# A change to a kernel

A Trainium2 kernel in Tile. Each change is traced through the code before it is run; then its result is given, and at the end why.

## The inputs

From the reference program:

~~~python
D_MODEL = 1024
BATCH = 1
SEQ = 1024
DEPTH = 1
N_MIXERS = 2
EPS = 1e-6
PLE_DIM = 256
SSD_EXPAND = 2
SSD_D_INNER = SSD_EXPAND * D_MODEL
SSD_HEAD_DIM = 64
SSD_N_HEADS = SSD_D_INNER // SSD_HEAD_DIM
SSD_N_GROUPS = 4
SSD_D_STATE = 128
SSD_CONV = 4
SSD_CHUNK = 128
SSD_CONV_DIM = SSD_D_INNER + 2 * SSD_N_GROUPS * SSD_D_STATE
SSD_IN_DIM = SSD_D_INNER + SSD_CONV_DIM + SSD_N_HEADS
SB_HEAD_DIM = 128
SB_N_HEADS = D_MODEL // SB_HEAD_DIM
SB_Q_BLOCK = 128
MOE_GROUPS = 8
MOE_EXPERTS_PER_GROUP = 8
MOE_EXPERTS = MOE_GROUPS * MOE_EXPERTS_PER_GROUP
MOE_TOP_K = 2
MOE_D_FF = 512
MOE_ROW_BLOCK = 128
N_SSD_LAYERS = (DEPTH + N_MIXERS - 1) // N_MIXERS
N_SB_LAYERS = DEPTH // N_MIXERS
kernel_name = "hybrid_ssd_stickbreaking_hmoe"
~~~

The reference program's inputs, by name, type and shape:

~~~text
x: float32 [1, 1024, 1024]
p: float32 [1, 1, 1024, 256]
ssd_norm: float32 [1, 1024]
ssd_w_in: float32 [1, 1024, 5152]
ssd_conv_w: float32 [1, 4, 3072]
ssd_conv_b: float32 [1, 3072]
ssd_dt_bias: float32 [1, 32]
ssd_a_log: float32 [1, 32]
ssd_d: float32 [1, 32]
ssd_gnorm: float32 [1, 2048]
ssd_w_out: float32 [1, 2048, 1024]
sb_norm: float32 [0, 1024]
sb_w_qkv: float32 [0, 1024, 3072]
sb_w_o: float32 [0, 1024, 1024]
moe_norm: float32 [1, 1024]
moe_w_rg: float32 [1, 1024, 8]
moe_b_rg: float32 [1, 8]
moe_w_re: float32 [1, 1024, 64]
moe_b_re: float32 [1, 64]
moe_w_gate: float32 [1, 64, 1024, 512]
moe_w_up: float32 [1, 64, 1024, 512]
moe_w_down: float32 [1, 64, 512, 1024]
ple_norm: float32 [1, 1024]
ple_w_gate: float32 [1, 1024, 1024]
ple_b_gate: float32 [1, 1024]
ple_w_proj: float32 [1, 256, 1024]
final_norm: float32 [1024]
~~~

## The kernel

This version passes the check below. Parts that the changes do not touch are left out, as marked.

~~~python
import math
from contextlib import ExitStack
import concourse.bass as bass
import concourse.tile as tile
from concourse import mybir
F32 = mybir.dt.float32
F32R = mybir.dt.float32r
BF = mybir.dt.bfloat16
I32 = mybir.dt.int32
U32 = mybir.dt.uint32
AF = mybir.ActivationFunctionType
OP = mybir.AluOpType
PSUM = bass.MemoryType.PSUM
DRAM = bass.MemoryType.DRAM
T, D = 1024, 1024
DI, NH, HD, NG, NS, Q = 2048, 32, 64, 4, 128, 128
NCH = T // Q
KD = D // 128
HT, HC = T // 2, NCH // 2
EPS = 1e-6
NE, NGR, EPG, FF = 64, 8, 8, 512
CAP, GCAP = 64, 256
PD = 256
NOROW = 1.0e6
RING = 7
def bcast_rows(ap, n, off, width, extra=None):
    return bass.AP(tensor=ap.tensor, offset=ap.offset + off, ap=[[0, n]] + (extra or []) + [[1, width]])
def r_(ap):
    return ap.bitcast(F32)
class K:
# ... lines 31 to 33 left out
    def pool(self, name, bufs=1, space=None, stack=None, **kw):
        if space is not None:
            kw["space"] = space
        return (stack or self.ctx).enter_context(self.tc.tile_pool(name=name, bufs=bufs, **kw))
    def rsqrt(self, out, ssq, n, tmp):
        nc = self.nc
        a, s, r = tmp
        nc.vector.tensor_scalar(a, ssq, 1.0 / n, EPS, op0=OP.mult, op1=OP.add)
        nc.scalar.activation(s, a, AF.Sqrt)
        nc.vector.reciprocal(r, s)
        nc.vector.tensor_mul(s, r, r)
        nc.vector.tensor_mul(s, s, a)
        nc.vector.tensor_scalar(s, s, -0.5, 1.5, op0=OP.mult, op1=OP.add)
        nc.vector.tensor_mul(out, r, s)
    def split(self, dst_h, dst_l, src):
        self.nc.scalar.activation(dst_h, src, AF.Copy)
        self.nc.vector.tensor_sub(dst_l, src, r_(dst_h))
    def consts(self):
# ... lines 52 to 56 left out
        self.ident = c.tile([128, 128], F32, name="ident")
        nc.vector.tensor_scalar(self.ident, jp, 0.0, None, op0=OP.is_equal)
# ... lines 59 to 61 left out
        self.ones = c.tile([128, 1], F32, name="ones")
        nc.vector.memset(self.ones, 1.0)
# ... lines 64 to 66 left out
        self.tris = c.tile([128, 128], BF, name="tris")
        nc.vector.tensor_scalar(self.tris, jp, 0.0, None, op0=OP.is_gt)
# ... lines 69 to 81 stand in the diff
        dsk = vec.tile([128, 16], F32, name="dsk")
        db = vec.tile([128, NH], F32, name="db")
        al = vec.tile([128, NH], F32, name="al")
        wd = vec.tile([128, KD, NH], F32, name="wd")
        wdh = vec.tile([128, KD, NH], F32R, name="wdh")
        wdl = vec.tile([128, KD, NH], F32R, name="wdl")
# ... lines 88 to 96 stand in the diff
        xTp = self.pool("xT", 1, **kw)
        w_in = a["w_in"].rearrange("(k p) c -> p k c", p=128)
        nc.sync.dma_start(g_bc, bcast_rows(a["ssd_norm"], 128, 0, D))
        def small_loads():
            nc.sync.dma_start(wd, w_in[:, :, 2 * DI + 1024:2 * DI + 1024 + NH])
            for t_, n in ((convw, "convw"), (convb, "convb"), (gn, "gnorm"), (dsk, "dskip")):
                nc.scalar.dma_start(t_, a[n])
            nc.scalar.dma_start(db, bcast_rows(a["dt_bias"], 128, 0, NH))
            nc.scalar.dma_start(al, bcast_rows(a["a_log"], 128, 0, NH))
            nc.scalar.activation(al, al, AF.Exp)
            self.split(wdh, wdl, wd)
# ... lines 108 to 116 stand in the diff
                nc.scalar.activation(xs, xt, AF.Square, accum_out=ss)
# ... lines 118 to 140 stand in the diff
            sh = [128, HC, NH]
# ... lines 142 to 147 stand in the diff
            nc.scalar.activation(e, e, AF.Exp)
            nc.vector.tensor_scalar(s, e, 2.0, None, op0=OP.add)
            nc.vector.reciprocal(s, s)
            nc.vector.tensor_mul(s, s, e)
            nc.vector.tensor_mul(q, s, s)
            nc.vector.tensor_scalar(e, q, 2.0 / 17, 2.0 / 15, op0=OP.mult, op1=OP.add)
            for n in (13, 11, 9, 7, 5, 3, 1):
                nc.vector.tensor_mul(e, e, q)
                nc.vector.tensor_scalar(e, e, 2.0 / n, None, op0=OP.add)
# ... lines 157 to 172 stand in the diff
            for i, c in enumerate(c0):
                nc.sync.dma_start(w[:, :, i * n:(i + 1) * n], w_in[:, :, c:c + n])
            return w
        def proj(w, i, x):
            wh = wsp.tile([128, KD, 128], F32R, name="wh")
            wl = wsp.tile([128, KD, 128], F32R, name="wl")
            self.split(wh, wl, w[:, :, i * 128:(i + 1) * 128])
            ps = self.ps_mm.tile([128, 512], F32, name="mm")
            mm3(ps, wh, wl, x)
            return ps
        def conv_tile(hf, w, i, x, m):
            raw = rawp.tile([128, 3 + HT], F32, name="raw")
            if hf == 0:
                nc.gpsimd.memset(raw[:, 0:3], 0.0)
            else:
                nc.gpsimd.tensor_copy(raw[:, 0:3], carry[:, m])
            ps = proj(w, i, x)
            nc.scalar.activation(raw[:, 3:], ps, AF.Copy)
            if hf == 0:
                nc.gpsimd.tensor_copy(carry[:, m], raw[:, HT:HT + 3])
            o = xbcp.tile([128, HT], F32, name="xbc")
            nc.scalar.activation(o, raw[:, 3:], AF.Identity, scale=convw[:, m, 3:4], bias=convb[:, m:m + 1])
            for j in range(3):
                nc.vector.scalar_tensor_tensor(o, raw[:, j:j + HT], convw[:, m, j:j + 1], o,
                                               op0=OP.mult, op1=OP.add)
            nc.scalar.activation(o, o, AF.Silu)
            return o
        def z_tile(w, i, x):
# ... lines 201 to 227 stand in the diff
                pxf = px.rearrange("p h d -> p (h d)")
                for j in range(4):
                    nc.tensor.transpose(pxf[:, j * 128:(j + 1) * 128], xT[j][:, cs], self.ident)
# ... lines 231 to 258 stand in the diff
                    nc.tensor.matmul(o, lhsT=xc[:, h], rhs=ac[:, h], start=True, stop=(cg == 0))
                    if cg:
                        nc.tensor.matmul(o, lhsT=state[:, h], rhs=ec[:, h], start=False, stop=True)
                if not last:
                    pst = self.ps_y.tile([128, 8, HD], F32, name="pst")
                    nc.tensor.matmul(pst, lhsT=bt, rhs=xd, start=True, stop=True)
                    if cg:
# ... lines 266 to 273 stand in the diff
                for j in range(4):
                    nc.vector.tensor_mul(yz[:, j], yz[:, j], zT[j][:, cs])
                yzs.append(yz)
# ... lines 277 to 309 stand in the diff
        self.meta = dp.tile([NGR * GCAP, 8], F32, name="meta")
        cp = self.pool("rc", 1, stack=st, reuse_waits="tile")
        fill = cp.tile([128, 16, 8], F32, name="fill")
        nc.gpsimd.memset(fill, 0.0)
        nc.gpsimd.memset(fill[:, :, 0:1], NOROW)
        nc.gpsimd.memset(fill[:, :, 1:3], -1.0)
        nc.gpsimd.dma_start(self.meta.rearrange("(p s) m -> p s m", p=128), fill)
        wr = cp.tile([128, KD, 72], F32, name="wr")
        nc.scalar.dma_start(wr[:, :, 0:8], a["w_rg"].rearrange("(k p) c -> p k c", p=128))
        nc.scalar.dma_start(wr[:, :, 8:72], a["w_re"].rearrange("(k p) c -> p k c", p=128))
        mg = cp.tile([128, KD], F32, name="mg")
        nc.scalar.dma_start(mg, a["moe_norm_kp"])
        for k in range(KD):
            nc.vector.tensor_scalar(wr[:, k], wr[:, k], mg[:, k:k + 1], None, op0=OP.mult)
# ... lines 324 to 336 stand in the diff
                    w = wp.tile([128, 2, D], F32, name="w")
                    nc.sync.dma_start(w, wo[:, k:k + 2])
                wh = wp.tile([128, D], F32R, name="wh")
# ... lines 340 to 364 stand in the diff
        nc.vector.tensor_reduce(cm[:, 0:1], pc[:, 0:8], axis=mybir.AxisListType.X, op=OP.max)
        nc.vector.tensor_reduce(cm[:, 1:2], pc[:, 8:72], axis=mybir.AxisListType.X, op=OP.max)
        nc.vector.tensor_scalar(cm[:, 2:3], cm[:, 0:1], float(GCAP), None, op0=OP.is_gt)
        nc.vector.scalar_tensor_tensor(cm[:, 3:4], cm[:, 1:2], float(CAP), cm[:, 2:3], op0=OP.is_gt, op1=OP.max)
        nc.vector.tensor_copy(self.flag[:, 0:1], cm[:, 3:4])
    def route(self, t, h, rp, pr_p, wr, rb, macc):
        nc = self.nc
        X = mybir.AxisListType.X
        def tl(name, w, dt=F32):
            return rp.tile([128, w], dt, name=name)
        me = tl("me", 8)
        u = tl("u", D)
        ss = tl("ss", 1)
# ... lines 378 to 394 stand in the diff
        nc.vector.max_index(ix, mx, L[:, 0:8])
        gi = tl("gi", 1)
        nc.vector.tensor_copy(gi, ix[:, 0:1])
        nm = tl("nm", 1)
        nc.vector.tensor_scalar(nm, mx[:, 0:1], -1.0, None, op0=OP.mult)
        eg = tl("eg", 8)
        sg = tl("sg", 1)
# ... lines 402 to 407 stand in the diff
        em = rp.tile([128, NGR, EPG], F32, name="em")
        nc.vector.tensor_mul(em, L[:, 8:72].rearrange("p (g e) -> p g e", g=NGR),
                             og[:, :, None].to_broadcast([128, NGR, EPG]))
        es = tl("es", 8)
        nc.vector.tensor_reduce(es, em.rearrange("p g e -> p e g"), axis=X, op=OP.add)
# ... lines 413 to 427 left out
        nc.vector.tensor_scalar(g8, gi, float(EPG), None, op0=OP.mult)
        nc.vector.tensor_scalar(id_, ei, g8, None, op0=OP.add)
        oh = rp.tile([128, 2, NE], F32, name="oh")
        for k in range(2):
            nc.vector.tensor_scalar(oh[:, k], self.iota[:, 0:NE], id_[:, k:k + 1], None, op0=OP.is_equal)
        nc.vector.tensor_copy(M[:, 0:8], og)
        nc.vector.tensor_add(M[:, 8:72], oh[:, 0], oh[:, 1])
# ... lines 435 to 440 stand in the diff
            nc.tensor.matmul(pp, lhsT=self.onesb, rhs=macc, start=False, stop=True)
        nc.vector.tensor_add(macc, macc, M)
        pos = tl("pos", 4)
        scr = tl("scr", NE)
        nc.vector.scalar_tensor_tensor(scr[:, 0:8], og, 1.0, pp[:, 0:8], op0=OP.mult, op1=OP.mult,
                                       accum_out=pos[:, 0:1])
        for k in range(2):
            nc.vector.scalar_tensor_tensor(scr, oh[:, k], 1.0, pp[:, 8:72], op0=OP.mult, op1=OP.mult,
                                           accum_out=pos[:, 1 + k:2 + k])
        nc.vector.scalar_tensor_tensor(me[:, 1:3], ei, float(CAP), pos[:, 1:3], op0=OP.mult, op1=OP.add)
# ... lines 451 to 454 left out
        nc.vector.tensor_scalar(de[:, 0:1], pos[:, 0:1], float(GCAP), NOROW, op0=OP.is_ge, op1=OP.mult)
        nc.vector.scalar_tensor_tensor(de[:, 1:2], gi, float(GCAP), pos[:, 0:1], op0=OP.mult, op1=OP.add)
        di = tl("di", 1, I32)
# ... lines 458 to 466 stand in the diff
        nc.scalar.dma_start(wpp, a["ple_w_proj"].rearrange("(k p) c -> p k c", p=128))
        pn = cp.tile([128, KD], F32, name="pn")
        nc.scalar.dma_start(pn, a["ple_norm_kp"])
        bg = cp.tile([128, D], F32, name="bg")
        nc.scalar.dma_start(bg, bcast_rows(a["ple_b_gate"], 128, 0, D))
        fn = cp.tile([128, D], F32, name="fn")
        nc.scalar.dma_start(fn, bcast_rows(a["final_norm"], 128, 0, D))
        mgp = cp.tile([128, KD], F32, name="mgp")
        nc.scalar.dma_start(mgp, a["moe_norm_pk"])
        for k in range(KD):
            nc.gpsimd.tensor_scalar(wpg[:, k], wpg[:, k], pn[:, k:k + 1], 1.0, op0=OP.mult, op1=OP.mult)
# ... lines 478 to 484 stand in the diff
            nc.gpsimd.memset(hg, 0.0)
            self.hgs.append(hg)
# ... lines 487 to 493 stand in the diff
        hgs, pgs, ring = self.hgs, self.pgs, self.ring
        kw = dict(stack=sa, reuse_waits="tile")
        gp = self.pool("gp", 1, **kw)
        wk = self.pool("wk2", 1, **kw)
        ps1 = self.pool("psb", 1, PSUM, sa, reuse_waits="tile")
        ps2 = self.pool("psc", 2, PSUM, sa, reuse_waits="tile")
# ... lines 500 to 502 left out
        def half(src, e, k0, n):
            w = ring.tile([128, 2048], F32, name="w")
            w3 = w.rearrange("p (k f) -> p k f", k=n)
# ... lines 506 to 516 stand in the diff
                nc.gpsimd.indirect_dma_start(out=hg[:, i], out_offset=None, in_=self.hd, in_offset=off,
                                             bounds_check=T - 1, oob_is_err=False)
                nc.gpsimd.indirect_dma_start(out=pg[:, i], out_offset=None, in_=a["p"], in_offset=off,
                                             bounds_check=T - 1, oob_is_err=False)
            G[g] = (m, ix, hg, pg)
        def prep(g):
            m, ix, hg, pg = G[g]
            S = gp.tile([128, 2, 512], F32R, name="S")
            ST = gp.tile([128, 2, 4, 128], F32R, name="ST", bufs=2)
# ... lines 526 to 535 stand in the diff
                nc.vector.tensor_scalar(s1, self.iota, m[:, i, 2:3], None, op0=OP.is_equal)
                nc.vector.tensor_add(S[:, i], s0, s1)
# ... lines 538 to 547 stand in the diff
                                     start=(i == 0), stop=(i == 1))
            nc.vector.tensor_copy(gw, pw)
            yield
            for k0 in range(0, KD, 2):
                uh, ul = [], []
                for i in range(2):
                    src = hg[:, i].rearrange("q (p k) -> q k p", k=KD)[:, k0:k0 + 2]
                    h_ = wk.tile([128, 2, 128], F32R, name="uh", bufs=4)
                    l_ = wk.tile([128, 2, 128], F32R, name="ul", bufs=4)
                    nc.scalar.activation(h_, src, AF.Copy, scale=m[:, i, 5:6])
                    nc.vector.scalar_tensor_tensor(l_, src, m[:, i, 5:6], r_(h_), op0=OP.mult, op1=OP.subtract)
                    uh.append(h_)
                    ul.append(l_)
                for k in range(2):
                    px = ps2.tile([128, 512], F32, name="pc")
                    for i in range(2):
                        nc.tensor.matmul(px, lhsT=uh[i][:, k], rhs=S[:, i], start=(i == 0), stop=False)
                        nc.tensor.matmul(px, lhsT=ul[i][:, k], rhs=S[:, i], start=False, stop=(i == 1))
                    nc.scalar.activation(XT[:, k0 + k], px, AF.Copy, scale=mgp[:, k0 + k:k0 + k + 1])
                yield
        def mm2(ps, xt, w, n, k0, K, cs=slice(None)):
# ... lines 569 to 576 left out
        def up(g, j, which):
            src, name = ((wg, "pgate"), (wu, "pup"))[which]
            e = g * EPG + 2 * j
            ps = ps1.tile([128, 512], F32, name=name)
# ... lines 581 to 597 left out
            pt = ps1.tile([128, 4, 128], F32, name="pt")
# ... lines 599 to 604 left out
        def down(g, j):
# ... lines 606 to 608 left out
            for k0 in (0, 2):
                w = [half(wd, e + b, k0, 2) for b in range(2)]
                for hf in range(2):
                    mm2(py[hf], lambda k, b: hT[:, k, 64 * b:64 * b + 64], w, 2, k0, 4,
                        slice(hf * 512, hf * 512 + 512))
                if k0 == 0:
                    yield
            for hf in range(2):
                cs = slice(hf * 512, hf * 512 + 512)
                yh = wk.tile([128, 512], F32R, name="yh")
                yl = wk.tile([128, 512], F32R, name="yl")
                self.split(yh, yl, py[hf])
                for i in range(2):
                    pc = ps2.tile([128, 512], F32, name="pc")
                    nc.tensor.matmul(pc, lhsT=ST[:, i, j], rhs=yh, start=True, stop=False)
                    nc.tensor.matmul(pc, lhsT=ST[:, i, j], rhs=yl, start=False, stop=True)
                    nc.vector.tensor_add(hg[:, i, cs], hg[:, i, cs], pc)
# ... lines 626 to 644 stand in the diff
            pT = wk.tile([128, 2, 128], F32, name="pT")
            nc.scalar.activation(pT, pt, AF.Copy)
            yield
            for hf in range(2):
                cs = slice(hf * 512, hf * 512 + 512)
                pq = psq.tile([128, 512], F32, name="pq")
                for k in range(KD):
                    nc.tensor.matmul(pq, lhsT=vT[:, k], rhs=wpg[:, k, cs], start=(k == 0), stop=(k == KD - 1))
                    if k % 2:
                        yield
                gt = wk.tile([128, 512], F32, name="gt")
                nc.vector.tensor_add(gt, pq, bg[:, cs])
# ... lines 657 to 669 left out
        def ple_g(g, i):
            m, ix, hg, pg = G[g][:4]
            return ple(hg[:, i], pg[:, i], lambda v: nc.gpsimd.indirect_dma_start(
                out=self.out, out_offset=bass.IndirectOffsetOnAxis(ap=ix[:, i:i + 1], axis=0), in_=v, in_offset=None,
                bounds_check=T - 1, oob_is_err=False))
        def chain(*gens):
            for x in gens:
                yield from x
        def steps(g):
            yield from up(g, 0, 0)
            yield from up(g, 0, 1)
            for j in range(1, 4):
                yield from up(g, j, 0)
                yield from down(g, j - 1)
# ... lines 684 to 700 stand in the diff
                next(nxt, None)
            for _ in nxt:
                pass
        for _ in chain(ple_g(NGR - 1, 0), ple_g(NGR - 1, 1)):
            pass
        sa.close()
        s2.close()
        self.general(ple, mgp)
    def all(self):
        self.consts()
        tail, sa = ExitStack(), ExitStack()
        ps = ExitStack()
# ... lines 713 to 725 stand in the diff
        tail.close()
    def general(self, ple, mgp):
        nc, tc, a = self.nc, self.tc, self.a
        over = nc.values_load(self.flag[:, 0:1], min_val=0, max_val=1)
        with tc.If(over != 0):
            st = ExitStack()
# ... lines 732 to 742 stand in the diff
                self.rsqrt(ss, ss, D, tmp)
                nc.vector.tensor_scalar(v, hs[:, t], ss, None, op0=OP.mult)
                vk = v.rearrange("q (p k) -> q k p", k=KD)
                for k in range(KD):
                    pt = ps2.tile([128, 128], F32, name="pc")
                    nc.tensor.transpose(pt, vk[:, k], self.ident)
# ... lines 749 to 755 stand in the diff
                    nc.sync.dma_start(w, a[n].rearrange("e (p k) f -> e p (k f)", k=r)[bass.ds(e, 1)]
                                      .rearrange("o p f -> (o p) f"))
                    ws.append(w.rearrange("p (k f) -> p k f", k=r))
                for t in range(8):
                    pg = ps.tile([128, 512], F32, name="fpg")
                    pu = ps.tile([128, 512], F32, name="fpu")
# ... lines 762 to 765 left out
                    sg = bp.tile([128, 512], F32, name="fsg")
# ... lines 767 to 769 left out
                    pt = ps2.tile([128, 4, 128], F32, name="pc")
# ... lines 771 to 774 left out
                    for hf in range(2):
                        cs = slice(hf * 512, hf * 512 + 512)
# ... lines 777 to 818 left out
~~~

## The check

Each version is built for the chip and then run in the instruction-level simulator with its race detector on. The run must end, and the outputs must be finite and agree with the reference within bounds. A version can fail by a data race, a semaphore race, a deadlock, NaN or inf, wrong values, a read of memory that it has not written, or a refusal by the build. The simulator fills memory that was never written with NaN and refuses most reads of bytes that still belong to an earlier tile. Tile gives a tile its slot at its first write; tiles of one tag take their slots in the order in which the code first writes them, while other ready work may be reordered; a deadlock over slots is found when the kernel is built.

## Change 1, to the kernel above

~~~diff
--- before.py
+++ after.py
@@ -69,13 +69,13 @@
         self.onesb = c.tile([128, 128], BF, name="onesb")
         nc.vector.memset(self.onesb, 1.0)
         self.flag = c.tile([1, 4], I32, name="flag")
-        self.gd = c.tile([128, 8, NE], F32, name="gd")
-    def ssd(self, st):
+    def ssd(self, left, right):
         nc, tc, a = self.nc, self.tc, self.a
         self.yn = self.pool("yn_d", space=DRAM).tile([DI, T], F32, name="yn")
         acd = self.pool("ac_d", space=DRAM).tile([NH, T], F32, name="acd")
-        kw = dict(stack=st, reuse_waits="tile")
-        vec = self.pool("vec", **kw)
+        kw = dict(stack=left, reuse_waits="tile")
+        kr = dict(stack=right, reuse_waits="tile", side="right")
+        vec = self.pool("vec", **kr)
         convw = vec.tile([128, 24, 4], F32, name="convw")
         convb = vec.tile([128, 24], F32, name="convb")
         gn = vec.tile([128, 16], F32, name="gn")
@@ -88,9 +88,9 @@
         g_bc = vec.tile([128, D], F32, name="g_bc")
         carry = vec.tile([128, 24, 3], F32, name="carry")
         stc = [vec.tile([128, 8, HD], F32, name=f"stc{g}") for g in range(NG)]
-        wk = self.pool("wk", 2, **kw)
-        xbcp = self.pool("xbc", 14, **kw)
-        zp = self.pool("zp", 8, **kw)
+        wk = self.pool("wk", 2, **kr)
+        xbcp = self.pool("xbc", 14, **kr)
+        zp = self.pool("zp", 8, **kr)
         rawp = self.pool("raw", 3, **kw)
         wraw = self.pool("wraw", 3, **kw)
         wsp = self.pool("wsp", 2, **kw)
@@ -108,9 +108,11 @@
         def x_half(hf):
             xh = xTp.tile([128, KD, HT], F32R, name="xh")
             xl = xTp.tile([128, KD, HT], F32R, name="xl")
-            for i in range(HC):
+            X[hf] = xh, xl
+            rows = []
+            def stats(i):
                 t = hf * HC + i
-                xt = wk.tile([128, D], F32, name="ac")
+                xt = wk.tile([128, D], F32, name="ac", bufs=3)
                 nc.sync.dma_start(xt, a["x"][t * 128:(t + 1) * 128, :])
                 xs = wk.tile([128, D], F32, name="ec")
                 ss = wk.tile([128, 1], F32, name="ss")
@@ -118,23 +120,32 @@
                 rs = wk.tile([128, 1], F32, name="rs1")
                 self.rsqrt(rs, ss, D, [wk.tile([128, 1], F32, name=f"tm{n}") for n in range(3)])
                 nc.vector.scalar_tensor_tensor(xs, xt, rs, g_bc, op0=OP.mult, op1=OP.mult)
+                rows.append(xs)
+            stats(0)
+            yield
+            stats(1)
+            yield
+            for i in range(HC):
                 ts = slice(i * 128, (i + 1) * 128)
                 for k0 in range(0, KD, 4):
                     pt = self.ps_tp.tile([128, 4, 128], F32, name="tp")
                     for k in range(4):
-                        nc.tensor.transpose(pt[:, k], xs[:, (k0 + k) * 128:(k0 + k + 1) * 128], self.ident)
+                        nc.tensor.transpose(pt[:, k], rows[i][:, (k0 + k) * 128:(k0 + k + 1) * 128], self.ident)
                     self.split(xh[:, k0:k0 + 4, ts], xl[:, k0:k0 + 4, ts], pt)
-            return xh, xl
+                if i + 2 < HC:
+                    stats(i + 2)
+                yield
         def mm3(ps, wh, wl, x):
             for k in range(KD):
                 nc.tensor.matmul(ps, lhsT=wh[:, k], rhs=x[0][:, k], start=(k == 0), stop=False)
                 nc.tensor.matmul(ps, lhsT=wh[:, k], rhs=x[1][:, k], start=False, stop=False)
                 nc.tensor.matmul(ps, lhsT=wl[:, k], rhs=x[0][:, k], start=False, stop=(k == KD - 1))
-        def step_sizes(hf, x):
+        def step_sizes(hf):
             dT = wk.tile([NH, HT], F32, name="dT", bufs=1)
             ps = self.ps_mm.tile([128, 512], F32, name="mm")
-            mm3(ps[:NH], wdh, wdl, x)
+            mm3(ps[:NH], wdh, wdl, X[hf])
             nc.scalar.activation(dT, ps[:NH], AF.Copy)
+            yield
             pt = self.ps_tp.tile([128, HC, NH], F32, name="tp")
             for c in range(HC):
                 nc.tensor.transpose(pt[:, c], dT[:, c * Q:(c + 1) * Q], self.ident[:NH, :NH])
@@ -142,6 +153,7 @@
             v, e, s, q = (wk.tile(sh, F32, name=n, bufs=1) for n in ("dv", "de", "ds", "dq"))
             dt_s = wk.tile(sh, F32, name="dt_s")
             acs = wk.tile(sh, F32, name="acs")
+            SZ[hf] = dt_s, acs
             nc.vector.tensor_add(v, pt, db[:, None, :].to_broadcast(sh))
             nc.vector.tensor_scalar(e, v, -1.0, None, op0=OP.mult)
             nc.vector.tensor_tensor(e, e, v, op=OP.min)
@@ -157,16 +169,18 @@
             nc.vector.tensor_mul(e, e, s)
             nc.vector.scalar_tensor_tensor(dt_s, v, 0.0, e, op0=OP.max, op1=OP.add)
             nc.vector.scalar_tensor_tensor(q, dt_s, -1.0, al[:, None, :].to_broadcast(sh), op0=OP.mult, op1=OP.mult)
+            yield
             pa = self.ps_tp.tile(sh, F32, name="tp")
             nc.tensor.matmul(pa, lhsT=self.tri, rhs=q, start=True, stop=True)
             nc.vector.tensor_copy(acs, pa)
+            yield
             pt = self.ps_tp.tile([NH, HC, 128], F32, name="tp")
             for c in range(HC):
                 nc.tensor.transpose(pt[:, c], acs[:, c], self.ident)
             aT = wk.tile([NH, HT], F32, name="aT", bufs=1)
             nc.scalar.activation(aT, pt, AF.Copy)
             nc.sync.dma_start(acd[:, hf * HT:(hf + 1) * HT], aT)
-            return dt_s, acs
+            yield
         def load(*c0):
             w = wraw.tile([128, KD, 256], F32, name="w")
             n = 256 // len(c0)
@@ -201,27 +215,36 @@
             o = zp.tile([128, HT], F32, name="z")
             nc.scalar.activation(o, proj(w, i, x), AF.Silu)
             return o
-        def project(hf, g, x):
+        def project(hf, g):
+            x = X[hf]
             w = load(2 * DI + g * 128, 2 * DI + 512 + g * 128)
+            xT, zT = [], []
             bT = conv_tile(hf, w, 0, x, 16 + g)
+            yield
             cT = conv_tile(hf, w, 1, x, 20 + g)
-            xT, zT = [], []
+            U[hf, g] = bT, cT, xT, zT
+            yield
             for j in range(2):
                 w = load(DI + g * 512 + j * 256)
-                xT += [conv_tile(hf, w, i, x, 4 * g + 2 * j + i) for i in range(2)]
+                for i in range(2):
+                    xT.append(conv_tile(hf, w, i, x, 4 * g + 2 * j + i))
+                    yield
             for j in range(2):
                 w = load(g * 512 + j * 256)
-                zT += [z_tile(w, i, x) for i in range(2)]
-            return bT, cT, xT, zT
-        def scan(hf, g, dt_s, acs, bT, cT, xT, zT):
-            state = stc[g] if hf else None
+                for i in range(2):
+                    zT.append(z_tile(w, i, x))
+                    yield
+        def scan(hf, g):
             hs = slice(8 * g, 8 * g + 8)
+            V = {"state": stc[g] if hf else None}
             yzs = []
-            ms = wk.tile([128, HC], F32, name="ms")
-            for c in range(HC):
+            sqs = wk.tile([128, HC, Q], F32, name="sqs")
+            def front(c):
+                dt_s, acs = SZ[hf]
+                bT, cT, xT, zT = U[hf, g]
                 cg = hf * HC + c
                 cs = slice(c * Q, (c + 1) * Q)
-                ac = wk.tile([128, 8, Q], F32, name="ac")
+                ac = wk.tile([128, 8, Q], F32, name="ac", bufs=3)
                 nc.sync.dma_start(ac, bass.AP(tensor=acd.tensor, offset=acd[8 * g:8 * g + 1, cg * Q:cg * Q + 1].offset,
                                               ap=[[0, 128], [T, 8], [1, Q]]))
                 px = self.ps_tp.tile([128, 8, HD], F32, name="tp")
@@ -231,28 +254,39 @@
                 pb = self.ps_tp.tile([128, 2, 128], F32, name="tp")
                 nc.tensor.transpose(pb[:, 0], bT[:, cs], self.ident)
                 nc.tensor.matmul(pb[:, 1], lhsT=bT[:, cs], rhs=cT[:, cs], start=True, stop=True)
+                ec = wk.tile([128, 8, Q], F32, name="ec")
+                nc.scalar.activation(ec, ac, AF.Exp)
+                for h in range(8):
+                    nc.vector.tensor_scalar(ac[:, h], ac[:, h], acs[:, c, 8 * g + h:8 * g + h + 1], 0.0,
+                                            op0=OP.subtract, op1=OP.min)
+                nc.scalar.activation(ac, ac, AF.Exp)
                 xc = wk.tile([128, 8, HD], F32, name="xc")
                 nc.vector.tensor_mul(xc, px, dt_s[:, c, hs][:, :, None].to_broadcast([128, 8, HD]))
                 bt = wk.tile([128, 128], F32, name="bt")
                 nc.scalar.activation(bt, pb[:, 0], AF.Copy)
                 cbm = wk.tile([128, 128], F32, name="cbm")
                 nc.vector.tensor_mul(cbm, pb[:, 1], self.tri)
-                ec = wk.tile([128, 8, Q], F32, name="ec")
-                nc.scalar.activation(ec, ac, AF.Exp)
-                for h in range(8):
-                    nc.vector.tensor_scalar(ac[:, h], ac[:, h], acs[:, c, 8 * g + h:8 * g + h + 1], 0.0,
-                                            op0=OP.subtract, op1=OP.min)
-                nc.scalar.activation(ac, ac, AF.Exp)
+                ed = wk.tile([128, 8], F32, name="ed")
+                xd = None
+                if cg < NCH - 1:
+                    nc.gpsimd.tensor_copy(ed, ec[:, :, Q - 1])
+                    xd = wk.tile([128, 8, HD], F32, name="xd")
+                    nc.vector.tensor_mul(xd, xc, ac[:, :, Q - 1:Q].to_broadcast([128, 8, HD]))
+                if cg:
+                    nc.gpsimd.tensor_mul(ec, ec, cT[:, cs][:, None, :].to_broadcast([128, 8, Q]))
+                nc.vector.tensor_mul(ac, ac, cbm[:, None, :].to_broadcast([128, 8, Q]))
+                V[c] = ac, ec, xc, bt, ed, xd
+            def back(c):
+                bT, cT, xT, zT = U[hf, g]
+                ac, ec, xc, bt, ed, xd = V.pop(c)
+                cg = hf * HC + c
+                cs = slice(c * Q, (c + 1) * Q)
+                state = V["state"]
                 last = cg == NCH - 1
                 if not last:
-                    xd = wk.tile([128, 8, HD], F32, name="xd")
-                    nc.vector.tensor_mul(xd, xc, ac[:, :, Q - 1:Q].to_broadcast([128, 8, HD]))
                     sn = stc[g] if c == HC - 1 else wk.tile([128, 8, HD], F32, name="st")
                     if cg:
-                        nc.vector.tensor_mul(sn, state, ec[:, :, Q - 1:Q].to_broadcast([128, 8, HD]))
-                nc.vector.tensor_mul(ac, ac, cbm[:, None, :].to_broadcast([128, 8, Q]))
-                if cg:
-                    nc.gpsimd.tensor_mul(ec, ec, cT[:, cs][:, None, :].to_broadcast([128, 8, Q]))
+                        nc.vector.tensor_mul(sn, state, ed[:, :, None].to_broadcast([128, 8, HD]))
                 py = self.ps_y.tile([128, 4, Q], F32, name="py")
                 for h in range(8):
                     o = py[64 * (h % 2):64 * (h % 2) + 64, h // 2]
@@ -266,8 +300,8 @@
                         nc.vector.tensor_add(sn, sn, pst)
                     else:
                         nc.vector.tensor_copy(sn, pst)
-                    state = sn
-                yz = wk.tile([128, 4, Q], F32, name="yz", bufs=5)
+                    V["state"] = sn
+                yz = wk.tile([128, 4, Q], F32, name="yz", bufs=6)
                 for j in range(4):
                     nc.vector.scalar_tensor_tensor(yz[:, j], xT[j][:, cs], dsk[:, 4 * g + j:4 * g + j + 1],
                                                    py[:, j], op0=OP.mult, op1=OP.add)
@@ -277,33 +311,67 @@
                 sq = wk.tile([128, 4, Q], F32, name="sq", bufs=1)
                 nc.scalar.activation(sq, yz, AF.Square)
                 nc.gpsimd.tensor_add(sq[:, 0:2], sq[:, 0:2], sq[:, 2:4])
-                nc.gpsimd.tensor_add(sq[:, 0], sq[:, 0], sq[:, 1])
-                pm = self.ps_tp.tile([128, 1], F32, name="tp")
-                nc.tensor.matmul(pm, lhsT=sq[:, 0], rhs=self.ones, start=True, stop=True)
-                nc.vector.tensor_copy(ms[:, c:c + 1], pm)
-            rs = wk.tile([128, HC], F32, name="rs")
-            self.rsqrt(rs, ms, 512, [wk.tile([128, HC], F32, name=f"nt{i}") for i in range(3)])
-            pr = self.ps_tp.tile([128, HC, 128], F32, name="tp")
-            for c in range(HC):
-                nc.tensor.transpose(pr[:, c], rs[:, c:c + 1].to_broadcast([128, 128]), self.ident)
-            for c in range(HC):
-                cg = hf * HC + c
-                for j in range(4):
-                    nc.vector.scalar_tensor_tensor(yzs[c][:, j], yzs[c][:, j], gn[:, 4 * g + j:4 * g + j + 1],
-                                                   pr[:, c], op0=OP.mult, op1=OP.mult)
-                nc.sync.dma_start(
-                    self.yn[g * 512:(g + 1) * 512, cg * Q:(cg + 1) * Q].rearrange("(j p) t -> p j t", p=128), yzs[c])
-        xs_ = [x_half(0), None]
+                nc.gpsimd.tensor_add(sqs[:, c], sq[:, 0], sq[:, 1])
+            def norm():
+                pm = self.ps_tp.tile([128, HC], F32, name="tp")
+                for c in range(HC):
+                    nc.tensor.matmul(pm[:, c:c + 1], lhsT=sqs[:, c], rhs=self.ones, start=True, stop=True)
+                rs = wk.tile([128, HC], F32, name="rs")
+                self.rsqrt(rs, pm, 512, [wk.tile([128, HC], F32, name=f"nt{i}") for i in range(3)])
+                V["rs"] = rs
+            def store():
+                pr = self.ps_tp.tile([128, HC, 128], F32, name="tp")
+                for c in range(HC):
+                    nc.tensor.transpose(pr[:, c], V["rs"][:, c:c + 1].to_broadcast([128, 128]), self.ident)
+                for c in range(HC):
+                    cg = hf * HC + c
+                    for j in range(4):
+                        nc.vector.scalar_tensor_tensor(yzs[c][:, j], yzs[c][:, j], gn[:, 4 * g + j:4 * g + j + 1],
+                                                       pr[:, c], op0=OP.mult, op1=OP.mult)
+                    nc.sync.dma_start(
+                        self.yn[g * 512:(g + 1) * 512, cg * Q:(cg + 1) * Q].rearrange("(j p) t -> p j t", p=128),
+                        yzs[c])
+            return front, back, norm, store
+        X, SZ, U = {}, {}, {}
+        for _ in x_half(0):
+            pass
         small_loads()
-        pend = None
-        for hf in range(2):
-            sizes = step_sizes(hf, xs_[hf])
-            for g in range(NG):
-                tiles = project(hf, g, xs_[hf])
-                if hf == 0 and g == NG - 1:
-                    xs_[1] = x_half(1)
-                scan(hf, g, *sizes, *tiles)
-    def out_router(self, st):
+        sizes = step_sizes(0)
+        prev, before = None, None
+        units = [(hf, g) for hf in range(2) for g in range(NG)]
+        for hf, g in units:
+            plan = {}
+            def at(t, f, *args):
+                plan.setdefault(t, []).append((f, args))
+            if g == 0:
+                for t in (1, 3, 5, 7):
+                    at(t, next, sizes, None)
+            if before:
+                at(0, before[3])
+            if prev:
+                front, back, norm, store = prev
+                for t, f, c in ((0, front, 0), (1, front, 1), (2, back, 0), (3, front, 2), (4, back, 1),
+                                (5, front, 3), (6, back, 2), (8, back, 3)):
+                    at(t, f, c)
+                at(9, norm)
+            if hf == 0 and g == NG - 1:
+                xg = x_half(1)
+                at(7, next, xg)
+                at(8, next, xg)
+            for t, _ in enumerate(project(hf, g)):
+                for f, args in plan.get(t, ()):
+                    f(*args)
+            before, prev = prev, scan(hf, g)
+            if hf == 0 and g == NG - 1:
+                for _ in xg:
+                    pass
+                sizes = step_sizes(1)
+        front, back, norm, store = prev
+        plan = {0: [before[3], lambda: front(0)], 1: [lambda: front(1)], 3: [lambda: back(0)], 5: [lambda: front(2)],
+                6: [lambda: back(1)], 8: [lambda: front(3)], 9: [lambda: back(2)], 11: [lambda: back(3)],
+                13: [norm], 15: [store]}
+        return lambda k: [f() for f in plan.get(k, ())]
+    def out_router(self, st, tail, after_tail):
         nc, tc, a = self.nc, self.tc, self.a
         dp = self.pool("hd_p", space=DRAM)
         self.hd = dp.tile([T, D], F32, name="hd")
@@ -324,13 +392,32 @@
         rb = cp.tile([128, 72], F32, name="rb")
         nc.scalar.dma_start(rb[:, 0:8], bcast_rows(a["b_rg"], 128, 0, 8))
         nc.scalar.dma_start(rb[:, 8:72], bcast_rows(a["b_re"], 128, 0, 64))
+        self.gd = cp.tile([128, 8, NE], F32, name="gd")
+        self.gdd = dp.tile([128, 8, NE], F32, name="gdd")
         macc = cp.tile([128, 72], BF, name="macc")
         nc.vector.memset(macc, 0.0)
         wp = self.pool("wo", 2, stack=st, reuse_waits="tile")
         rp = self.pool("rt", 2, stack=st, reuse_waits="tile")
         po_p, pr_p = self.ps_mm, self.ps_tp
         wo = a["w_out"].rearrange("(k p) c -> p k c", p=128)
-        for t0, n in ((0, 2), (2, 2), (4, 2), (6, 2)):
+        def route_all(t0, po):
+            for i, p in enumerate(po):
+                t = t0 + i
+                h = rp.tile([128, D], F32, name="h")
+                nc.sync.dma_start(h, a["x"][t * 128:(t + 1) * 128])
+                for hf in range(2):
+                    cs = slice(hf * 512, hf * 512 + 512)
+                    nc.vector.tensor_add(h[:, cs], h[:, cs], p[hf])
+                nc.sync.dma_start(self.hd[t * 128:(t + 1) * 128], h)
+                hs[t] = h
+            gens = [self.route(t0 + i, hs[t0 + i], rp, pr_p, wr, rb, macc) for i in range(len(po))]
+            for _ in zip(*gens):
+                yield
+            yield
+        hs = {}
+        side = iter(())
+        for n_, t0 in enumerate((0, 2, 4, 6)):
+            n = 2
             po = [[po_p.tile([128, 512], F32, name="mm") for _ in range(2)] for _ in range(n)]
             for k in range(16):
                 if k % 2 == 0:
@@ -340,25 +427,28 @@
                 wl = wp.tile([128, D], F32R, name="wl")
                 self.split(wh, wl, w[:, k % 2])
                 y = wp.tile([128, 256], F32, name="y", bufs=3)
-                nc.scalar.dma_start(y[:, :n * 128], self.yn[k * 128:(k + 1) * 128, t0 * 128:(t0 + n) * 128])
+                nc.scalar.dma_start(y, self.yn[k * 128:(k + 1) * 128, t0 * 128:(t0 + n) * 128])
                 yh = wp.tile([128, 256], F32R, name="yh")
                 yl = wp.tile([128, 256], F32R, name="yl")
-                self.split(yh[:, :n * 128], yl[:, :n * 128], y[:, :n * 128])
+                self.split(yh, yl, y)
                 for i in range(n):
                     for hf in range(2):
                         cs, ts = slice(hf * 512, hf * 512 + 512), slice(i * 128, i * 128 + 128)
                         nc.tensor.matmul(po[i][hf], lhsT=yh[:, ts], rhs=wh[:, cs], start=(k == 0), stop=False)
                         nc.tensor.matmul(po[i][hf], lhsT=yh[:, ts], rhs=wl[:, cs], start=False, stop=False)
                         nc.tensor.matmul(po[i][hf], lhsT=yl[:, ts], rhs=wh[:, cs], start=False, stop=(k == 15))
-            for i in range(n):
-                t = t0 + i
-                h = rp.tile([128, D], F32, name="h")
-                nc.sync.dma_start(h, a["x"][t * 128:(t + 1) * 128])
-                for hf in range(2):
-                    cs = slice(hf * 512, hf * 512 + 512)
-                    nc.vector.tensor_add(h[:, cs], h[:, cs], po[i][hf])
-                nc.sync.dma_start(self.hd[t * 128:(t + 1) * 128], h)
-                self.route(t, h, rp, pr_p, wr, rb, macc)
+                if n_ == 0:
+                    tail(k)
+                next(side, None)
+            if n_ == 0:
+                after_tail()
+            for _ in side:
+                pass
+            side = route_all(t0, po)
+            next(side)
+        for _ in side:
+            pass
+        nc.scalar.dma_start(self.gdd, self.gd)
         pc = pr_p.tile([1, 72], F32, name="tp")
         nc.tensor.matmul(pc, lhsT=self.onesb[:, 0:1], rhs=macc, start=True, stop=True)
         cm = rp.tile([1, 4], F32, name="cm")
@@ -378,17 +468,20 @@
         nc.scalar.activation(u, h, AF.Square, accum_out=ss)
         self.rsqrt(me[:, 5:6], ss, D, [tl(f"rt{i}", 1) for i in range(3)])
         nc.vector.tensor_scalar(u, h, me[:, 5:6], None, op0=OP.mult)
+        yield
         uT = rp.tile([128, KD, 128], F32, name="uT", bufs=1)
         for k0 in (0, 4):
             pt = pr_p.tile([128, 4, 128], F32, name="tp")
             for k in range(4):
                 nc.tensor.transpose(pt[:, k], u[:, (k0 + k) * 128:(k0 + k + 1) * 128], self.ident)
             nc.scalar.activation(uT[:, k0:k0 + 4], pt, AF.Copy)
+        yield
         pl = pr_p.tile([128, 72], F32, name="tp")
         for k in range(KD):
             nc.tensor.matmul(pl, lhsT=uT[:, k], rhs=wr[:, k], start=(k == 0), stop=(k == KD - 1))
         L = tl("L", 72)
         nc.vector.tensor_add(L, pl, rb)
+        yield
         mx = tl("mx", 8)
         ix = tl("ix", 8, U32)
         nc.vector.max(mx, L[:, 0:8])
@@ -402,6 +495,7 @@
         nc.scalar.activation(eg, L[:, 0:8], AF.Exp, bias=nm, accum_out=sg)
         gw = tl("gw", 1)
         nc.vector.reciprocal(gw, sg)
+        yield
         M = tl("M", 72, BF)
         og = tl("og", 8)
         nc.vector.tensor_scalar(og, self.iota[:, 0:8], gi, None, op0=OP.is_equal)
@@ -435,6 +529,7 @@
         gt = tl("gt", NE)
         nc.vector.tensor_scalar(gt, oh[:, 1], me[:, 4:5], None, op0=OP.mult)
         nc.vector.scalar_tensor_tensor(self.gd[:, t], oh[:, 0], me[:, 3:4], gt, op0=OP.mult, op1=OP.add)
+        yield
         pp = pr_p.tile([128, 72], F32, name="tp")
         nc.tensor.matmul(pp, lhsT=self.tris, rhs=M, start=True, stop=(t == 0))
         if t:
@@ -458,9 +553,10 @@
         nc.vector.tensor_add(di, de[:, 0:1], de[:, 1:2])
         nc.gpsimd.indirect_dma_start(out=self.meta, out_offset=bass.IndirectOffsetOnAxis(ap=di[:, 0:1], axis=0),
                                      in_=me, in_offset=None, bounds_check=NGR * GCAP - 1, oob_is_err=False)
+        yield
     def moe_weights(self, st):
         nc, a = self.nc, self.a
-        cp = self.pool("mc", 1, stack=st, reuse_waits="tile")
+        cp = self.pool("mc", 1, stack=st, reuse_waits="tile", side="right")
         wpg = cp.tile([128, KD, D], F32, name="wpg")
         nc.scalar.dma_start(wpg, a["ple_w_gate"].rearrange("(k p) c -> p k c", p=128))
         wpp = cp.tile([128, 2, D], F32, name="wpp")
@@ -478,7 +574,7 @@
         self.pl = (wpg, wpp, bg, fn, mgp)
     def moe_buffers(self, st):
         nc = self.nc
-        hp = self.pool("hgp", 1, stack=st, reuse_waits="tile")
+        hp = self.pool("hgp", 1, stack=st, reuse_waits="tile", side="right")
         self.hgs, self.pgs = [], []
         for i in range(3):
             hg = hp.tile([128, 2, D], F32, name=f"hg{i}")
@@ -487,7 +583,7 @@
             pg = hp.tile([128, 2, PD], F32, name=f"pg{i}")
             nc.gpsimd.memset(pg, 0.0)
             self.pgs.append(pg)
-        self.ring = self.pool("ring", RING, stack=st, reuse_waits="tile")
+        self.ring = self.pool("ring", RING, stack=st, reuse_waits="tile", side="right")
     def moe(self, s2, sa):
         nc, tc, a = self.nc, self.tc, self.a
         wpg, wpp, bg, fn, mgp = self.pl
@@ -506,11 +602,12 @@
             nc.sync.dma_start(w3, src[e, :, k0:k0 + n])
             return w3
         G = {}
+        mall = gp.tile([128, 2 * NGR, 8], F32, name="mall")
+        nc.scalar.dma_start(mall, self.meta.rearrange("(i p) c -> p i c", p=128))
+        iall = gp.tile([128, 2 * NGR], I32, name="iall")
+        nc.vector.tensor_copy(iall, mall[:, :, 0])
         def fetch(g):
-            m = gp.tile([128, 2, 8], F32, name="m", bufs=3)
-            nc.scalar.dma_start(m, self.meta[g * GCAP:(g + 1) * GCAP].rearrange("(i p) c -> p i c", p=128))
-            ix = gp.tile([128, 2], I32, name="ix", bufs=3)
-            nc.vector.tensor_copy(ix, m[:, :, 0])
+            m, ix = mall[:, 2 * g:2 * g + 2], iall[:, 2 * g:2 * g + 2]
             hg, pg = hgs[g % 3], pgs[g % 3]
             for i in range(2):
                 off = bass.IndirectOffsetOnAxis(ap=ix[:, i:i + 1], axis=0)
@@ -526,10 +623,9 @@
             gw = gp.tile([128, 4], F32, name="gw", bufs=2)
             XT = gp.tile([128, KD, 512], F32, name="XT")
             G[g] += (ST, gw, XT)
-            pw = ps1.tile([128, 4], F32, name="pt")
             Sw = []
             for i in range(2):
-                s0 = wk.tile([128, 512], F32, name="s0")
+                s0 = wk.tile([128, 512], F32, name="gt")
                 s1 = wk.tile([128, 512], F32, name="s1")
                 sw = wk.tile([128, 512], F32, name="sw", bufs=2)
                 nc.vector.tensor_scalar(s0, self.iota, m[:, i, 1:2], None, op0=OP.is_equal)
@@ -538,10 +634,13 @@
                 nc.vector.tensor_scalar(s1, s1, m[:, i, 4:5], None, op0=OP.mult)
                 nc.vector.scalar_tensor_tensor(sw, s0, m[:, i, 3:4], s1, op0=OP.mult, op1=OP.add)
                 Sw.append(sw)
+            yield
+            for i in range(2):
                 pt = ps2.tile([128, 4, 128], F32, name="pc")
                 for j in range(4):
                     nc.tensor.transpose(pt[:, j], r_(S[:, i, j * 128:(j + 1) * 128]), self.ident)
                 nc.scalar.activation(ST[:, i], pt, AF.Copy)
+            pw = ps1.tile([128, 4], F32, name="pt")
             for j in range(4):
                 for i in range(2):
                     nc.tensor.matmul(pw[:, j:j + 1], lhsT=Sw[i][:, j * 128:(j + 1) * 128], rhs=self.ones,
@@ -626,19 +725,19 @@
             yield
         def ple(h, p, store, wk=wk, ps2=ps2, psq=None):
             psq = psq or ps1
-            v = wk.tile([128, D], F32, name="v")
-            ss = wk.tile([128, 2], F32, name="ss")
+            v = wk.tile([128, D], F32, name="v", bufs=2)
+            ss = wk.tile([128, 2], F32, name="ss", bufs=2)
             tmp = [wk.tile([128, 1], F32, name=f"n{i}") for i in range(3)]
             nc.scalar.activation(v, h, AF.Square, accum_out=ss[:, 0:1])
             self.rsqrt(ss[:, 0:1], ss[:, 0:1], D, tmp)
             nc.vector.tensor_scalar(v, h, ss[:, 0:1], None, op0=OP.mult)
+            yield
             vT = wk.tile([128, KD, 128], F32, name="vT")
             for k0 in (0, 4):
                 pt = ps2.tile([128, 4, 128], F32, name="pc")
                 for k in range(4):
                     nc.tensor.transpose(pt[:, k], v[:, (k0 + k) * 128:(k0 + k + 1) * 128], self.ident)
                 nc.scalar.activation(vT[:, k0:k0 + 4], pt, AF.Copy)
-            yield
             pt = ps2.tile([128, 2, 128], F32, name="pc")
             for k in range(2):
                 nc.tensor.transpose(pt[:, k], p[:, k * 128:(k + 1) * 128], self.ident)
@@ -684,17 +783,22 @@
                 yield from up(g, j, 1)
         fetch(0)
         fetch(1)
-        for _ in prep(0):
+        nxt = prep(0)
+        for _ in nxt:
             pass
         for g in range(NGR):
             fill = chain(ple_g(g - 1, 0), ple_g(g - 1, 1)) if g else iter(())
+            nxt = prep(g + 1) if g + 1 < NGR else iter(())
             for n, _ in enumerate(steps(g)):
                 next(fill, None)
+                if n in (8, 20):
+                    next(fill, None)
+                if n in (16, 21):
+                    next(nxt, None)
             for _ in fill:
                 pass
             if g + 2 < NGR:
                 fetch(g + 2)
-            nxt = prep(g + 1) if g + 1 < NGR else iter(())
             next(nxt, None)
             next(nxt, None)
             for _ in down(g, 3):
@@ -713,13 +817,14 @@
         self.ps_mm = self.pool("ps_mm", 4, PSUM, ps)
         self.ps_tp = self.pool("ps_tp", 2, PSUM, ps)
         self.ps_y = self.pool("ps_y", 1, PSUM, ps)
-        self.ssd(sa)
+        s2, right = ExitStack(), ExitStack()
+        rest = self.ssd(sa, right)
         sa.close()
-        self.moe_weights(tail)
-        s2 = ExitStack()
-        self.moe_buffers(s2)
-        sa = ExitStack()
-        self.out_router(sa)
+        def after():
+            right.close()
+            self.moe_weights(tail)
+            self.moe_buffers(s2)
+        self.out_router(sa, rest, after)
         sa.close()
         ps.close()
         self.moe(s2, sa)
@@ -732,11 +837,13 @@
             bp = self.pool("fb", 1, stack=st)
             ps = self.pool("fps", 1, PSUM, st)
             ps2 = self.pool("fps2", 2, PSUM, st)
+            gd = bp.tile([128, 8, NE], F32, name="fgd")
+            nc.sync.dma_start(gd, self.gdd)
             hs = bp.tile([128, 8, D], F32, name="hs")
             uT = bp.tile([128, KD, T], F32, name="fuT")
             nc.sync.dma_start(hs, self.hd.rearrange("(t p) c -> p t c", p=128))
             for t in range(8):
-                v = bp.tile([128, D], F32, name="v")
+                v = bp.tile([128, D], F32, name="fv")
                 ss = bp.tile([128, 1], F32, name="fss")
                 tmp = [bp.tile([128, 1], F32, name=f"n{i}") for i in range(3)]
                 nc.scalar.activation(v, hs[:, t], AF.Square, accum_out=ss)
@@ -749,7 +856,7 @@
                     nc.scalar.activation(uT[:, k, t * 128:(t + 1) * 128], pt, AF.Copy, scale=mgp[:, k:k + 1])
             with tc.For_i(0, NE, 1) as e:
                 ge = bp.tile([128, 8], F32, name="ge")
-                nc.vector.tensor_copy(ge, self.gd[:, :, bass.ds(e, 1)].rearrange("p t o -> p (t o)"))
+                nc.vector.tensor_copy(ge, gd[:, :, bass.ds(e, 1)].rearrange("p t o -> p (t o)"))
                 ws = []
                 for n, r in (("w_gate", KD), ("w_up", KD), ("w_down", 4)):
                     w = bp.tile([128, 4096], F32, name="f" + n)
~~~

### Trace

1. The hunks, in order.
   - consts/ssd: drops `gd` from consts and puts `vec`, `wk`, `xbc` and `zp` on a right side.
   - x_half: becomes a generator; `ac` gets bufs=3 and rows live in `ec`.
   - step_sizes: a generator with four yields, filling `SZ`.
   - project: a generator filling `U`.
   - scan: split into front, back, norm and store; new tiles `sqs`, `ed`; `yz` bufs=6; `pm` holds four columns.
   - driver: a plan per unit, and a returned tail of 16 slots.
   - out_router: `gd`, `gdd`, `route_all` over two `route` generators, tail calls during `n_ == 0`.
   - route: five inner yields and a final one; tags `uT` (bufs=1) and `tp`.
   - moe pools: move to the right side.
   - moe: `mall`/`iall` for all groups, `s0` takes tag `gt`, prep gains a yield, `v` and `ss` get bufs=2.
   - all/general: new closing order, `fgd` loaded from `gdd`, `v` renamed `fv`.

2. x_half. Do two rows in `ec` (2 bufs) collide with scan's `ec`? In unit (0,3), fronts 0..3 write `ec` at t=0,1,3,5. `stats(0)` at t=7 takes front 2's slot, whose last reader is `back(2)` at t=6. `stats(1)` at t=8 takes front 3's slot; `back(3)` sits earlier in the t=8 list, because `at(t, f, c)` is called before the `xg` entries. `stats(2)` comes after the transposes of `rows[0]`. Nothing waits on a later line. `xh` for hf=1 is first written after project (0,3) has run, so its bufs=1 slot waits only on earlier reads.

3. step_sizes. Entries at t=1,3,5,7 of a g==0 unit run its four segments. `SZ[hf]` is set in the second; the last stores `acd`. The first front of that half runs at t=0 of the next unit, so both exist. In unit (1,0), prev is scan (0,3) and reads `SZ[0]`; `dt_s` and `acs` have two slots. Closed.

4. project and scan. project yields 1+1+4+4=10 times, t=0..9, so `at(9, norm)` fires.
   - Slots of `xc`, `bt`, `xd`, `ed`, `ec` (2 each): fronts 0 and 1, then back 0, front 2, back 1, front 3. At most two are live.
   - `xbc`: six per unit, tile n reuses tile n-14, which belongs to a unit at least two back whose backs end at t=8 of the unit before. `zp` reuses two units back, likewise finished.
   - `ed` is copied from `ec[:, :, Q - 1]` before `ec` is multiplied by cT, so the decay is the raw exponential. At cg=7 it is neither written nor read.
   - `state`: `st` holds two; c=3 of hf=0 writes `stc[g]`, read at hf=1.
   - `yz`: the store of unit u-2 runs at t=0, before `back(0)` of u-1 at t=2, so at most four are held.

5. norm. Four matmuls with start=True target adjacent columns of one bank. The Trainium skill's page on PSUM says a starting matmul clears bits, not data, and none of these accumulates later, so all four columns survive. `rsqrt` reads `pm` as its only PSUM input on VectorE. Legal.

6. Tail. After the loop, `before` is unit 6, normed at t=9 of unit 7, and `prev` is unit 7. Tail slots 0..15 run within k=0..15 of `n_ == 0`. The pass t0=0 reads yn columns 0..255 and t0=2 reads 256..511, all from hf=0, stored earlier. Columns from 512 are read at t0=4, after both stores. The tail uses `ps_tp` and `ps_y`, not the four `mm` banks held by `po`. PSUM stays at 4+2+2=8 banks.

7. route_all, `po`. The first `next(side)` runs the adds out of `p[hf]` before the next `po` is written, so the `mm` slots turn over. Closed.

8. route under zip. `gens` holds two generators, and `for _ in zip(*gens): yield` advances gen 0, then gen 1, one segment each. With t=0 and t=1 of the first pair:
   - round 1: `u` for each; `u` has 2 slots.
   - round 2, gen 0: `uT = rp.tile([128, KD, 128], F32, name="uT", bufs=1)`, two `pt` of tag `tp`, copied to uT(0). Then the new `yield`.
   - round 2, gen 1: uT(1), two `pt` of tag `tp`, copied to uT(1).
   - round 3, gen 0: `pl = pr_p.tile([128, 72], F32, name="tp")`, matmuls reading `uT[:, k]`, i.e. uT(0).

   Before the change, one call of `route` finished before the next began, so uT(0) was read before uT(1) was written. Now the order in code is write uT(0), write uT(1), read uT(0), with one slot.

9. Could reordering save it? uT(1) is first written by `nc.scalar.activation(uT[:, k0:k0 + 4], pt, AF.Copy)` of gen 1; it needs uT(0)'s slot, free only after gen 0's eight `pl` matmuls. Those matmuls could be pulled ahead of the copies if they had a PSUM slot. Their tile has tag `tp`, in `pr_p = self.ps_tp`, built by `self.pool("ps_tp", 2, PSUM, ps)`: two slots.
   Tag order of first writes: gen 0 pt(k0=0), pt(k0=4), gen 1 pt(k0=0), pt(k0=4), gen 0 pl.
   - Gen 0's two are freed by the copies into uT(0).
   - Gen 1's two take slots 0 and 1 and are filled by transposes of `u`(1).
   - Gen 0's pl is fifth, needing one of the two slots, both held by gen 1's pt(k0=0) and pt(k0=4).
   - Each of these pt is freed by its copy into uT(1), which needs uT(0) released.
   - uT(0) is released by the matmuls into gen 0's pl.

   The ring is closed: pl(0) → pt(1) → uT(1) → uT(0) → pl(0). Since tiles of one tag are first written in code order, pl(0) cannot overtake gen 1's two. No other owner can free a third `tp` slot, and the tail and after_tail are finished in code before `side` is created. The suspicion stands on every schedule.

10. Remaining places. `gd` is written for all eight t by `route` before `nc.scalar.dma_start(self.gdd, self.gd)`, and `general` loads `fgd` from it. `mall` is loaded after the last scatter into `meta`, in code order. In prep, `pw` moves next to its matmuls, while `Sw` keeps two `sw` slots for two tiles. The right-side pools of moe open after `right.close()`; the space total cannot be formed, since several lines are left out. None of these precedes or removes the ring.

11. Weighing. The scan pipeline closes at each tag. The pairing of two routes around a single `uT` slot and two `tp` slots makes a cycle of slot waits in the first pair already, independent of timing. The forecast is that the build's scheduler finds no instruction able to proceed and reports a deadlock.

Verdict before the run: it deadlocks (chance of passing: 4 in 100).

### Result

The version deadlocked.

~~~text
DeadlockException: Deadlock detected!
Tile me_6962 (needed by I-7261, InstIota from kernel.py::547) is waiting for a slot of tag 'me' (without tag= or offset=, a tile's tag is its name) of pool 'rt' (bufs=2); all of that tag's slots are held by me_6373, me_6388.
Tile tp_6479 (needed by I-6480, InstMatmult from kernel.py::481) is waiting for a slot of tag 'tp' (without tag= or offset=, a tile's tag is its name) of pool 'ps_tp' (bufs=2); all of that tag's slots are held by tp_6445, tp_6451.
Tile h_7542 (needed by I-7543, InstDMACopy from kernel.py::407) is waiting for a slot of tag 'h' (without tag= or offset=, a tile's tag is its name) of pool 'rt' (bufs=2); all of that tag's slots are held by h_6952, h_6957.
Tile w_8569 (needed by I-8570, InstDMACopy from kernel.py::602) is waiting for a slot of tag 'w' (without tag= or offset=, a tile's tag is its name) of pool 'ring' (bufs=7); all of that tag's slots are held by w_8528, w_8530, w_8540, w_8542, w_8555, w_8557, w_8567.
Tile uT_6444 (needed by I-6450, InstActivation from kernel.py::477) is waiting for a slot of tag 'uT' (without tag= or offset=, a tile's tag is its name) of pool 'rt' (bufs=1); all of that tag's slots are held by uT_6431.
Tile mm_7582 (needed by I-7598, InstMatmult from kernel.py::437) is waiting for a slot of tag 'mm' (without tag= or offset=, a tile's tag is its name) of pool 'ps_mm' (bufs=4); all of that tag's slots are held by mm_6992, mm_6993, mm_6994, mm_6995.
Tile yh_7688 (needed by I-7690, InstActivation from kernel.py::49) is waiting for a slot of tag 'yh' (without tag= or offset=, a tile's tag is its name) of pool 'wo' (bufs=2); all of that tag's slots are held by yh_7594, yh_7642.
Tile y_7884 (needed by I-7885, InstDMACopy from kernel.py::430) is waiting for a slot of tag 'y' (without tag= or offset=, a tile's tag is its name) of pool 'wo' (bufs=3); all of that tag's slots are held by y_7686, y_7734, y_7822.
[cut]
~~~

## Trying a fix

Steps 8 and 9 found it: uT_6444 waits for uT_6431, while tp_6479, the first route's `pl`, waits for tp_6445 and tp_6451, the second's `pt`. Dropping the `yield` before `pl` orders each `uT` read before the next write; a second `uT` buffer costs 4 KiB.

~~~diff
--- before.py
+++ after.py
@@ -476,5 +476,4 @@
                 nc.tensor.transpose(pt[:, k], u[:, (k0 + k) * 128:(k0 + k + 1) * 128], self.ident)
             nc.scalar.activation(uT[:, k0:k0 + 4], pt, AF.Copy)
-        yield
         pl = pr_p.tile([128, 72], F32, name="tp")
         for k in range(KD):
~~~

Each route now writes its two `pt`, fills `uT` and finishes `pl` in one segment, so two `tp` slots and one `uT` suffice, and both generators still end in the same round. No space is added. What remains is what the deadlock hid: the `gt` tag now shared by `prep` and `ple`, whose later lines are left out, and the earlier `prep` steps. The ring itself is closed, so passing is likely. Chance of passing: 80 in 100.

The patched version passed the check.

The run confirms that the reordered code builds and that its outputs pass in the simulator; it was not run on a chip. The patch cures the fault. It gives up one point of the change, where the second route's transposes could come in code between the first's `uT` copies and its `pl` matmuls; the other yields of `route` stay. The risk that the forecast named in tag `gt` did not show.

## Why change 1 failed

The rule that decides the case is stated with the check: tiles of one tag are first written in code order. So the first route's `pl` could not be placed ahead of the second route's `pt` tiles. Before the change each call of `route` ran to its end, which read `uT` out before the next call wrote it.

On a chip. The build stops while the instructions are being ordered, so no program exists and nothing reaches a chip.

The trace in hindsight. The forecast was right, and by the true cause: steps 8 and 9 decided it, and both hold. The patched version settles the doubts of steps 2 to 6 and 10 for the check. Step 10 left the space total open because of left-out lines; the patched version adds no tile and was built.

To carry over. When calls that ran one after another are turned into generators advanced in step, list for each segment the tiles still to be read after its `yield`. Where a tag has fewer slots than such tiles, check that the reads which free a slot do not themselves wait, through a tag whose tiles are first written in code order, for the tile that wants that slot.
